# A change to a kernel

A Trainium2 kernel in Tile for eight cores. Each change is traced through the code before it is run; then its result is given, and at the end why.

## The inputs

From the reference program:

~~~python
D_MODEL = 1024
BATCH = 1
SEQ = 512
DEPTH = 1
HEAD_DIM = 64
D_MIX = D_MODEL
NSA_WIDTH = D_MIX // 2
NSA_HEADS = NSA_WIDTH // HEAD_DIM
NSA_KV_HEADS = 2
NSA_GQA = NSA_HEADS // NSA_KV_HEADS
KV_WIDTH = NSA_KV_HEADS * HEAD_DIM
CMP_BLOCK = 32
CMP_STRIDE = 16
CMP_HIDDEN = 2 * HEAD_DIM
SEL_BLOCK = 64
SEL_TOPK = 16
WINDOW = 512
Q_BLOCK = 64
N_BRANCH = 3
RWKV_WIDTH = D_MIX - NSA_WIDTH
RWKV_HEADS = RWKV_WIDTH // HEAD_DIM
DECAY_LORA = 64
AAA_LORA = 64
GATE_LORA = 128
D_FF = 4 * D_MODEL
RMS_EPS = 1e-6
GN_EPS = HEAD_DIM * 1e-5
NEG_BIG = -1e30
FORCED_SCORE = 1e6
NSA_SIZES = (NSA_WIDTH,) + (KV_WIDTH,) * 6 + (NSA_HEADS * N_BRANCH,)
RWKV_SIZES = (RWKV_WIDTH,) * 3 + (DECAY_LORA, AAA_LORA, GATE_LORA)
NSA_COLS = sum(NSA_SIZES)
RWKV_COLS = sum(RWKV_SIZES)
D_IN_PROJ = NSA_COLS + RWKV_COLS
kernel_name = 'hybrid_nsa_rwkv7_layer'
_first_inputs = setup_float32
_narrow_inputs = setup_float32
~~~

The reference program's inputs, by name, type and shape, before any split over the cores:

~~~text
x: bfloat16 [1, 512, 1024]
ln_mix_g: bfloat16 [1, 1024]
w_in: bfloat16 [1, 1024, 3096]
nsa_gate_b: bfloat16 [1, 24]
q_norm_g: bfloat16 [1, 64]
kc_norm_g: bfloat16 [1, 64]
ks_norm_g: bfloat16 [1, 64]
kw_norm_g: bfloat16 [1, 64]
cmp_k_pos: bfloat16 [1, 32, 64]
cmp_k_w1: bfloat16 [1, 2048, 128]
cmp_k_w2: bfloat16 [1, 128, 64]
cmp_v_pos: bfloat16 [1, 32, 64]
cmp_v_w1: bfloat16 [1, 2048, 128]
cmp_v_w2: bfloat16 [1, 128, 64]
rwkv_mu: bfloat16 [1, 1792]
rwkv_w0: bfloat16 [1, 512]
rwkv_w2: bfloat16 [1, 64, 512]
rwkv_a0: bfloat16 [1, 512]
rwkv_a2: bfloat16 [1, 64, 512]
rwkv_g2: bfloat16 [1, 128, 512]
rwkv_k_k: bfloat16 [1, 512]
rwkv_k_a: bfloat16 [1, 512]
rwkv_r_k: bfloat16 [1, 8, 64]
rwkv_lnx_w: bfloat16 [1, 512]
rwkv_lnx_b: bfloat16 [1, 512]
w_out: bfloat16 [1, 1024, 1024]
ln_ffn_g: bfloat16 [1, 1024]
w_ff1: bfloat16 [1, 1024, 4096]
w_ff2: bfloat16 [1, 4096, 1024]
~~~

## The kernel

This version passes the check below. Parts that the changes do not touch are left out, as marked.

~~~python
import numpy as np
import ml_dtypes
import concourse.bass as bass
from concourse import mybir
F32 = mybir.dt.float32
BF = mybir.dt.bfloat16
AF = mybir.ActivationFunctionType
OP = mybir.AluOpType
AX = mybir.AxisListType
T = 512
D = 1024
C1 = -0.5 * float(np.exp(-0.5))
NEG = -1.0e30
EIGHT = ("core_a", "core_b", "hbm")
def input_shard_spec():
    return {
        "nsa_gate_b": (None, EIGHT),
        "rwkv_w0": (None, EIGHT),
        "rwkv_a0": (None, EIGHT),
        "rwkv_w2": (None, None, EIGHT),
        "rwkv_a2": (None, None, EIGHT),
        "rwkv_g2": (None, None, EIGHT),
# ... lines 23 to 30 left out
def _bf16_constants():
    i = np.arange(128)
    ident = np.eye(128)
    half = (i[:, None] // 64 == i[None, :] // 64).astype(np.float64)
    pairmean = half / 64.0
    pairones = half
    center = np.eye(128) - pairmean
    row, col = i[:, None], i[None, :]
    same = row // 16 == col // 16
# ... lines 40 to 44 left out
    parts = [ident, pairmean, pairones, center, up_blk, lo_blk, lo_off, up_strict, up_incl]
    return np.concatenate([np.asarray(p, np.float32) for p in parts], axis=1).astype(ml_dtypes.bfloat16)
def _alibi_tables():
    p = np.arange(128)[:, None]
    s = np.arange(512)[None, :] - 384
    n = np.arange(32)[None, None, :]
    t = np.arange(128)[:, None, None] + 128 * np.arange(4)[None, :, None]
    dc = t - (n * 16 + 31)
    ok = (dc >= 0) & (n < 31)
    full = np.zeros((8, 128, 512 + 128), np.float32)
    for h in range(8):
        m = 2.0 ** -(h + 1)
        full[h, :, :512] = np.where(p >= s, -m * (p - s), NEG)
        full[h, :, 512:] = np.where(ok, -m * dc, NEG).reshape(128, 128)
    return full, ok.astype(np.float32).reshape(128, 128).astype(ml_dtypes.bfloat16)
def kernel(tc, ins, outs):
    nc = tc.nc
# ... lines 62 to 75 left out
    ):
        def bank(tag, bufs, dt=F32, p=128, f=512):
            return ps.tile([p, f], dt, name=tag, tag=tag, bufs=bufs)
        def mm(**kw):
            return bank("mm", 4, **kw)
        def cb(**kw):
            return bank("cb", 4, **kw)
        cst = keep.tile([128, 1152], BF, name="cst")
        tab = keep.tile([128, 640], F32, name="tab")
        valid = keep.tile([128, 4, 32], BF, name="valid")
# ... lines 86 to 93 left out
        wo = keep.tile([128, 8, 1024], BF, name="wo")
        f1 = keep.tile([128, 8, 2048], BF, name="f1")
        f2 = keep.tile([128, 16, 1024], BF, name="f2")
        xres = keep.tile([128, 1024], BF, name="xres")
        mine = keep.tile([128, 2, 4, 128], BF, name="mine")
        va = keep.tile([128, 8], F32, name="va")
        vec = keep.tile([128, 46], F32, name="vec")
        eps = keep.tile([128, 4], F32, name="eps")
        zer = keep.tile([128, 128], BF, name="zer")
        nc.gpsimd.memset(zer[:], 0.0)
        onesb = keep.tile([128, 4], BF, name="onesb")
        nc.gpsimd.memset(onesb[:], 1.0)
        onesf = keep.tile([128, 64], F32, name="onesf")
# ... lines 107 to 113 left out
        warm = sb.tile([128, 512], BF, name="warm", tag="sqy")
        nc.gpsimd.memset(warm[:], 0.5)
        xt_ = [pr.tile([128, 1024], BF, name="x", tag="x", bufs=4) for _ in range(4)]
        xd = ins["x"][0].rearrange("(t p) d -> p t d", p=128)
        gbc = pr.tile([128, 1024], BF, name="gbc")
        wi = ins["w_in"][0].rearrange("(k p) c -> p k c", p=128)
        w_lo = pr.tile([128, 8, 128], BF, name="w_lo")
        w_xg = pr.tile([128, 8, 128], BF, name="w_xg")
        w_kq = pr.tile([128, 8, 2, 64], BF, name="w_kq")
        w_vr = pr.tile([128, 8, 2, 64], BF, name="w_vr")
        w_ks = sb.tile([128, 8, 2, 64], BF, name="w_ks")
        w_kv = sb.tile([128, 8, 2, 64], BF, name="w_kv")
        w_tm = sb.tile([128, 8, 131], BF, name="w_tm")
        R0 = 1304
        ra = pr.tile([8, 128], BF, name="ra")
        rb_ = sb.tile([46, 128], BF, name="rb")
# ... lines 130 to 152 left out
        w2d = sb.tile([128, 2, 64], BF, name="w2d")
        nc.gpsimd.dma_start(out=w2d[0:64, 0, :], in_=ins["rwkv_w2"][0])
        nc.gpsimd.dma_start(out=w2d[64:128, 0, :], in_=ins["rwkv_a2"][0])
        g2 = sb.tile([128, 64], BF, name="g2")
# ... lines 157 to 162 left out
        cw1 = sb.tile([128, 2, 16, 128], BF, name="cw1")
        cw2 = sb.tile([128, 2, 64], BF, name="cw2")
# ... lines 165 to 169 left out
        gb = sb.tile([128, 3], BF, name="gb")
# ... lines 171 to 180 left out
        ss = sb.tile([128, 4], F32, name="ss")
        rsd = sb.tile([128, 4], F32, name="rsd")
        xT = sb.tile([128, 8, 512], BF, name="xT")
        junk = pr.tile([128, 1024], BF, name="junk", bufs=1)
        ENG = mybir.EngineType
        b13 = []
        def proj_tiles2(p, parts, toks):
            for o, ws in parts:
                for t in toks:
                    i = t % 2
                    for k in range(8):
                        for p0, w in ws:
                            m = w.shape[-1]
                            nc.tensor.matmul(p[p0 : p0 + m, o + i * 128 : o + i * 128 + 128], lhsT=w[:, k, :], rhs=xT[:, k, t * 128 : t * 128 + 128], start=(k == 0), stop=(k == 7))
        def proj13(hf, toks):
            proj_tiles2(b13[hf], ((0, [(0, w_lo)]), (256, [(0, w_kq[:].rearrange("p k a c -> p k (a c)"))])), toks)
# ... lines 197 to 199 left out
        for _ in range(14):
            nc.tensor.matmul(pwm[:], lhsT=warm[:, 0:128], rhs=warm[:], start=True, stop=True)
        for t in range(4):
            nc.scalar.activation(junk[:], xt_[t][:], AF.Square, accum_out=ss[:, t : t + 1])
            nc.gpsimd.tensor_scalar(out=ss[:, t : t + 1], in0=ss[:, t : t + 1], scalar1=1.0 / D, scalar2=1e-6, op0=OP.mult, op1=OP.add)
            last_pow = nc.gpsimd.tensor_tensor(out=rsd[:, t : t + 1], in0=ss[:, t : t + 1], in1=eps[:, 2:3], op=OP.pow)
            nc.vector.scalar_tensor_tensor(out=xt_[t][:], in0=xt_[t][:], scalar=rsd[:, t : t + 1], in1=gbc[:], op0=OP.mult, op1=OP.mult)
        nc.gpsimd.tensor_copy(w2d[:, 1, :], w2d[:, 0, :])
        b13.append(mm())
        b13.append(mm())
        for t in range(4):
            pt = cb(dt=BF, f=1024)
# ... lines 212 to 226 left out
        omu = keep.tile([128, 4], F32, name="omu")
        nc.vector.tensor_scalar(out=omu[:], in0=va[:, 0:4], scalar1=-1.0, scalar2=1.0, op0=OP.mult, op1=OP.add)
        gs = keep.tile([128, 4], F32, name="gs")
        nc.gpsimd.memset(gs[0:64, 0:2], 0.5)
        nc.vector.tensor_scalar(out=gs[64:128, 0:1], in0=va[64:128, 5:6], scalar1=0.5, scalar2=None, op0=OP.mult)
        nc.vector.tensor_scalar(out=gs[64:128, 1:2], in0=va[64:128, 5:6], scalar1=-0.5, scalar2=1.0, op0=OP.mult, op1=OP.add)
        hb = keep.tile([128, 2], F32, name="hb")
        nc.vector.tensor_scalar(out=hb[:], in0=va[:, 6:8], scalar1=0.5, scalar2=None, op0=OP.mult)
# ... lines 235 to 238 left out
        def rdma(**kw):
            i1 = nc.gpsimd.dma_start(**kw)
            tc.add_manual_dep(i1.ins, last_pow.ins.name, nosync(), reason="after the norms")
# ... lines 242 to 251 left out
        for nm, pool in (("z3", pr), ("z4", pr), ("z1", sb), ("z2", sb)):
            zs[nm] = pool.tile([128, 512], F32, name=nm)
        bnd = pr.tile([128, 4], F32, name="bnd")
        def shift_mix(p, n0, n, rows, j, nm, prev=None):
            z = zs[nm][rows]
            nc.scalar.activation(z[:, n0 : n0 + n], p, AF.Identity, scale=omu[rows, j : j + 1])
            nc.vector.scalar_tensor_tensor(out=z[:, n0 + 1 : n0 + n], in0=p[:, 0 : n - 1], scalar=va[rows, j : j + 1], in1=z[:, n0 + 1 : n0 + n], op0=OP.mult, op1=OP.add)
            if prev is not None:
                nc.vector.scalar_tensor_tensor(out=z[:, n0 : n0 + 1], in0=prev, scalar=va[rows, j : j + 1], in1=z[:, n0 : n0 + 1], op0=OP.mult, op1=OP.add)
            return z[:, n0 : n0 + n]
        f32t = lambda nm, p=128, pool=pr: pool.tile([p, 512], F32, name=nm)
        lo = pr.tile([128, 512], BF, name="lo")
        thw, tha, e2, ea = (f32t(n) for n in ("thw", "tha", "e2", "ea"))
        gf, tg_ = tha, zs["z4"]
        sg = sb.tile([128, 512], BF, name="sg")
        ones = pr.tile([128, 256], F32, name="ones")
        nc.gpsimd.memset(ones[:], 1.0)
        Ls = pr.tile([128, 513], F32, name="Ls")
        nc.gpsimd.memset(Ls[:, 0:1], 0.0)
        wst = sb.tile([64, 4], F32, name="wst")
        sqk = pr.tile([128, 512], BF, name="sqk")
        ssk = pr.tile([128, 4], F32, name="ssk")
        rsk = pr.tile([128, 4], F32, name="rsk")
        bk = sb.tile([128, 4, 128], BF, name="bk")
        ar = sb.tile([128, 4, 2, 128], BF, name="ar")
        vb = pr.tile([128, 512], BF, name="vb")
        vt = sb.tile([128, 4, 64], BF, name="vt")
        bkt = sb.tile([128, 4, 128], BF, name="bkt")
        tanhs = []
        c4 = lambda ap: ap.rearrange("p (c t) -> p c t", t=128)
        def window(ap, n):
            return bass.AP(tensor=ap.tensor, offset=ap.offset, ap=[list(ap.ap[0]), [128, 2], [1, n]])
        d1 = pr.tile([128, 4, 129], F32, name="d1")
        qf = sb.tile([128, 512], F32, name="qf")
        def head_a(hf):
# ... lines 287 to 293 left out
            z3 = shift_mix(pb_[:, 0:256], s, 256, slice(0, 128), 2, "z3", bnd[:, 0:1] if hf else None)
            tanhs.append(nc.scalar.activation(lo[0:64, hs], z3[0:64], AF.Tanh))
            nc.vector.tensor_copy(lo[64:128, hs], z3[64:128])
            z1 = shift_mix(pb_[0:64, 256:512], s, 256, slice(0, 64), 0, "z1", bnd[0:64, 1:2] if hf else None)
            nc.scalar.activation(sqk[0:64, hs], z1, AF.Square, scale=va[0:64, 4:5])
            nc.gpsimd.tensor_copy(zs["z1"][64:128, hs], z1)
            pwa, pab = cb(), cb()
            nc.tensor.matmul(pwa[:, 0:256], lhsT=w2d[0:64].rearrange("p a c -> p (a c)"), rhs=lo[0:64, hs], start=True, stop=True)
            nc.tensor.matmul(pab[:, 0:256], lhsT=w2d[64:128].rearrange("p a c -> p (a c)"), rhs=lo[64:128, hs], start=True, stop=True)
            tanhs.append(nc.scalar.activation(thw[:, hs], pwa[:, 0:256], AF.Tanh, scale=0.5, bias=hb[:, 0:1]))
            tanhs.append(nc.scalar.activation(tha[:, hs], pab[:, 0:256], AF.Tanh, scale=0.5, bias=hb[:, 1:2]))
        def head_a2(hf):
            s = 256 * hf
            cs = slice(2 * hf, 2 * hf + 2)
            psk = cb()
            for i in range(2):
                nc.tensor.matmul(psk[:, i : i + 1], lhsT=sqk[0:64, s + i * 128 : s + i * 128 + 128], rhs=pairones[0:64, 0:1], start=True, stop=True)
            nc.vector.tensor_scalar(out=ssk[:, cs], in0=psk[:, 0:2], scalar1=1e-24, scalar2=None, op0=OP.max)
            nc.gpsimd.tensor_tensor(out=rsk[:, cs], in0=ssk[:, cs], in1=eps[:, 2:4], op=OP.pow)
        prks = {}
        def head_b1(hf):
            s = 256 * hf
            hs = slice(s, s + 256)
            cs = slice(2 * hf, 2 * hf + 2)
            z1 = zs["z1"][:, hs]
            dg = pr.tile([128, 2, 128], F32, name="dg", bufs=2)
            nc.vector.tensor_tensor(out=dg[:], in0=ident.unsqueeze(1).broadcast_to([128, 2, 128]), in1=rsk[:, cs].unsqueeze(2).broadcast_to([128, 2, 128]), op=OP.mult)
            prk = cb()
            nc.tensor.matmul(prk[0:64, 0:256], lhsT=onesf[:], rhs=dg[:].rearrange("p a t -> p (a t)"), start=True, stop=True)
            prks[hf] = prk
        def head_b2(hf):
# ... lines 325 to 328 left out
            prk = prks[hf]
            nc.vector.tensor_tensor_scan(out=Ls[:, 1 + s : 257 + s], data0=thw[:, hs], data1=ones[:], initial=Ls[:, s : s + 1] if hf else 0.0, op0=OP.add, op1=OP.add)
            mid = c4(Ls[:, 1 + s : 257 + s])[:, :, 63:64]
            nc.vector.tensor_tensor(out=d1[:, cs, :], in0=window(Ls[:, s : s + 257], 129), in1=mid.broadcast_to([128, 2, 129]), op=OP.subtract)
            nc.scalar.activation(e2[:, hs], d1[:, cs, 1:129], AF.Exp, scale=-C1)
            nc.scalar.activation(ea[0:64, hs], d1[0:64, cs, 0:128], AF.Exp, scale=C1)
            nc.scalar.activation(ea[64:128, hs], d1[64:128, cs, 1:129], AF.Exp, scale=C1)
            nc.gpsimd.tensor_scalar(out=gf[:, hs], in0=tha[:, hs], scalar1=gs[:, 0:1], scalar2=gs[:, 1:2], op0=OP.mult, op1=OP.add)
            nc.vector.tensor_tensor(out=gf[:, hs], in0=gf[:, hs], in1=e2[:, hs], op=OP.mult)
            nc.vector.scalar_tensor_tensor(out=z1[0:64], in0=z1[0:64], scalar=va[0:64, 4:5], in1=prk[0:64, 0:256], op0=OP.mult, op1=OP.mult)
# ... lines 339 to 341 left out
        def r_part(hf):
            s = 256 * hf
            hs = slice(s, s + 256)
            cs = slice(2 * hf, 2 * hf + 2)
            z2 = zs["z2"][:, hs]
            nc.vector.tensor_tensor(out=ar[64:128, cs, 1, :], in0=c4(z2[64:128]), in1=c4(ea[64:128, hs]), op=OP.mult)
            nc.scalar.copy(ar[0:64, cs, 1, :], ar[64:128, cs, 1, :])
        i64 = ident[0:64, 0:64]
        v2 = lambda ap: ap.rearrange("p (c a) -> p c a", c=2)
        def evac(dst, src, eng):
            if eng == 0:
                nc.vector.tensor_copy(dst, src)
            else:
                nc.scalar.copy(dst, src)
# ... lines 356 to 358 left out
        def tl(name, *shape):
            tag = {"ee20": "q40", "ee21": "q41", "ee40": "q80", "ee41": "q81", "ee0": "q20", "ee1": "q21", "xa10": "s10", "xa11": "s11", "xa20": "s20", "xa21": "s21", "xa30": "s30", "xa31": "s31"}.get(name, name)
            return md.tile([128, *shape], BF, name=name, tag=tag)
        sqn = {"q2": 0, "q4": 1, "q8": 0, "ee2": 0, "ee4": 1}
        def squares(h, src, name, want=(0, 1)):
            dst = tl(name + str(h.i), 2, 2, 128)
            p = cb()
            for i in range(2):
                for a in want:
                    nc.tensor.matmul(p[:, i * 256 + a * 128 : i * 256 + a * 128 + 128], lhsT=src(i, 1 - a), rhs=src(i, a), start=True, stop=True)
            pv_ = p[:].rearrange("p (c a t) -> p c a t", c=2, a=2)
            if len(want) == 2:
                evac(dst[:], pv_, (sqn[name] + h.i + 1) % 2)
            else:
                evac(dst[:, :, want[0], :], pv_[:, :, want[0], :], (sqn[name] + h.i + 1) % 2)
            return dst
        def apply(h, lhs, rhs, name, add=True):
            dst = tl(name + str(h.i), 2, 128)
            p = cb()
            for i in range(2):
                o = p[:, i * 128 : i * 128 + 128]
                nc.tensor.matmul(o, lhsT=lhs(i), rhs=rhs[:, i], start=True, stop=True)
            pv_ = p[:, 0:256].rearrange("p (c t) -> p c t", c=2)
            if add:
                nc.vector.tensor_tensor(out=dst[:], in0=pv_, in1=rhs[:], op=OP.add)
            else:
                nc.vector.tensor_copy(dst[:], pv_)
            return dst
        def s_pre(h):
            pt = cb()
            for i in range(2):
                c = 2 * h.i + i
                nc.tensor.matmul(pt[:, 128 + i * 128 : 256 + i * 128], lhsT=bk[:, c, :], rhs=ident, start=True, stop=True)
                nc.tensor.matmul(pt[:, i * 64 : i * 64 + 64], lhsT=vb[0:64, c * 128 : c * 128 + 128], rhs=center[0:64, 0:64], start=True, stop=True)
            cs = slice(2 * h.i, 2 * h.i + 2)
            nc.scalar.copy(vt[:, cs], v2(pt[:, 0:128]))
            nc.scalar.copy(bkt[:, cs], v2(pt[:, 128:384]))
        def s_mats(h):
            h.dd, h.oo, h.ak, h.rk, h.rb = (tl(n + str(h.i), 2, k * 128) for n, k in (("dd", 2), ("oo", 1), ("ak", 1), ("rk", 1), ("rb", 1)))
            pA = cb()
            for i in range(2):
                c = 2 * h.i + i
                nc.tensor.matmul(pA[:, i * 128 : i * 128 + 128], lhsT=bk[0:64, c], rhs=ar[0:64, c, 0], start=True, stop=True)
                nc.tensor.matmul(pA[:, 256 + i * 128 : 384 + i * 128], lhsT=ar[0:64, c, 0], rhs=bk[0:64, c], start=True, stop=True)
            nc.vector.tensor_tensor(out=h.dd[:].rearrange("p a (c t) -> p a c t", c=2), in0=pA[:].rearrange("p (a c t) -> p a c t", a=2, c=2), in1=m_dd.rearrange("p (a t) -> p a t", a=2).unsqueeze(2).broadcast_to([128, 2, 2, 128]), op=OP.mult)
            nc.scalar.copy(h.oo[:], v2(pA[:, 256:512]))
            nc.gpsimd.tensor_tensor(out=h.oo[:], in0=h.oo[:], in1=m_off.unsqueeze(1).broadcast_to([128, 2, 128]), op=OP.mult)
        def s_mats2(h):
            pB, pC = cb(), cb()
            for i in range(2):
                c = 2 * h.i + i
                nc.tensor.matmul(pB[:, i * 256 : i * 256 + 256], lhsT=bk[64:128, c], rhs=ar[64:128, c].rearrange("p a t -> p (a t)"), start=True, stop=True)
                nc.tensor.matmul(pC[:, i * 128 : i * 128 + 128], lhsT=bk[0:64, c], rhs=ar[0:64, c, 1], start=True, stop=True)
            raw = md.tile([128, 3, 2, 128], BF, name="raw", bufs=2)
            nc.scalar.copy(raw[:, 0:2], pB[:].rearrange("p (c a t) -> p a c t", c=2, a=2))
            nc.scalar.copy(raw[:, 2], v2(pC[:, 0:256]))
            bc = lambda m: m.unsqueeze(1).broadcast_to([128, 2, 128])
            nc.gpsimd.tensor_tensor(out=h.ak[:], in0=raw[:, 0], in1=bc(m_us), op=OP.mult)
            nc.gpsimd.tensor_tensor(out=h.rb[:], in0=raw[:, 2], in1=bc(m_ui), op=OP.mult)
            nc.gpsimd.tensor_tensor(out=h.rk[:], in0=raw[:, 1], in1=bc(m_ui), op=OP.mult)
        def s_q2(h):
            h.q2 = squares(h, lambda i, a: h.dd[:, 1 - a, i * 128 : i * 128 + 128], "q2")
            h.s1 = tl("s1" + str(h.i), 2, 128)
            nc.gpsimd.tensor_tensor(out=h.s1[:], in0=v2(h.dd[:, 0]), in1=ident.unsqueeze(1).broadcast_to([128, 2, 128]), op=OP.add)
        def s_xr(h):
            h.xr = tl("xr" + str(h.i), 2, 128)
            p = cb()
            for i in range(2):
                c = 2 * h.i + i
                nc.tensor.matmul(p[:, i * 128 : i * 128 + 64], lhsT=ar[0:64, c, 0], rhs=i64, start=True, stop=True)
                nc.tensor.matmul(p[:, i * 128 + 64 : i * 128 + 128], lhsT=h.ak[:, i], rhs=vt[:, c], start=True, stop=True)
            nc.scalar.copy(h.xr[:], v2(p[:, 0:256]))
        def s_q4(h):
            h.q4 = squares(h, lambda i, a: h.q2[:, i, a], "q4")
            h.s2 = apply(h, lambda i: h.q2[:, i, 0], h.s1, "s2")
        def s_q8(h):
            h.q8 = squares(h, lambda i, a: h.q4[:, i, a], "q8", want=(0,))
            h.s3 = apply(h, lambda i: h.q4[:, i, 0], h.s2, "s3")
        def s_s4(h):
            h.s4 = apply(h, lambda i: h.q8[:, i, 0], h.s3, "s4")
        def s_ee(h):
            h.ee = tl("ee" + str(h.i), 2, 2, 128)
            p = cb()
            for i in range(2):
                nc.tensor.matmul(p[:, i * 256 : i * 256 + 128], lhsT=h.s4[:, i], rhs=h.oo[:, i], start=True, stop=True)
                nc.tensor.matmul(p[:, i * 256 + 128 : i * 256 + 256], lhsT=h.oo[:, i], rhs=h.s4[:, i], start=True, stop=True)
            evac(h.ee[:], p[:].rearrange("p (c a t) -> p c a t", c=2, a=2), h.i)
            h.x1 = apply(h, lambda i: h.s4[:, i], h.xr, "xa1", add=False)
        def s_ee2(h):
            h.ee2 = squares(h, lambda i, a: h.ee[:, i, a], "ee2")
            h.x2 = apply(h, lambda i: h.ee[:, i, 1], h.x1, "xa2")
        def s_ee4(h):
            h.ee4 = squares(h, lambda i, a: h.ee2[:, i, a], "ee4", want=(1,))
            h.x3 = apply(h, lambda i: h.ee2[:, i, 1], h.x2, "xa3")
        def s_xf(h):
            h.xf = apply(h, lambda i: h.ee4[:, i, 1], h.x3, "xa4")
        qt = md.tile([64, 4, 128], BF, name="qt")
        hw = md.tile([64, 3, 64], F32, name="hw")
        gt = md.tile([64, 2, 64], BF, name="gt")
        ms = md.tile([64, 4, 64], BF, name="ms")
        def s_state(h):
            cset = (0, 1) if h.i == 0 else (2,)
            pG = cb()
            for n_, c in enumerate(cset):
                i = c - 2 * h.i
                o = pG[0:64, n_ * 64 : n_ * 64 + 64]
                nc.tensor.matmul(o, lhsT=bkt[:, c, 0:64], rhs=h.xf[:, i, 64:128], start=True, stop=False)
                nc.tensor.matmul(o, lhsT=bkt[:, c, 64:128], rhs=vt[:, c], start=False, stop=True)
                if c > 0:
                    o = pG[0:64, 128:192]
                    nc.tensor.matmul(o, lhsT=h.xf[:, i, 0:64], rhs=bkt[:, c, 0:64], start=True, stop=False)
                    nc.tensor.matmul(o, lhsT=i64, rhs=i64, start=False, stop=True)
            nc.scalar.copy(gt[:, h.i], pG[0:64, 128:192])
            n = len(cset)
            c0 = cset[0]
            nc.vector.tensor_tensor(out=hw[:, c0 : c0 + n], in0=pG[0:64, 0 : n * 64].rearrange("p (c v) -> p c v", c=n), in1=wst[:, c0 : c0 + n].unsqueeze(2).broadcast_to([64, n, 64]), op=OP.mult)
            if h.i == 0:
                nc.vector.tensor_copy(ms[:, 1], hw[:, 0])
            pQ = cb()
            for i in range(2):
                c = 2 * h.i + i
                o = pQ[0:64, i * 128 : i * 128 + 128]
                nc.tensor.matmul(o, lhsT=h.xf[:, i, 0:64], rhs=h.rb[:, i], start=True, stop=False)
                nc.tensor.matmul(o, lhsT=i64, rhs=ar[0:64, c, 1], start=False, stop=True)
            nc.scalar.copy(qt[:, 2 * h.i : 2 * h.i + 2], v2(pQ[0:64, 0:256]))
        def s_state2(h):
            c = 1 + h.i
            pm = cb()
            nc.tensor.matmul(pm[0:64, 0:64], lhsT=gt[:, c - 1], rhs=ms[:, c], start=True, stop=True)
            nc.vector.scalar_tensor_tensor(out=ms[:, c + 1], in0=pm[0:64, 0:64], scalar=wst[:, c : c + 1], in1=hw[:, c], op0=OP.mult, op1=OP.add)
        gg = md.tile([64, 512], F32, name="gg", tag="w_ks")
        gw = md.tile([64, 512], F32, name="gw", tag="gbc")
        rk = md.tile([128, 512], BF, name="rk", tag="vb")
        bv = md.tile([64, 512], F32, name="bv", tag="e2")
        sqy = md.tile([128, 512], BF, name="sqy", tag="sqy")
        rsy = md.tile([64, 512], F32, name="rsy", tag="junk")
        z2 = zs["z2"]
        def s_gate():
            pg = cb()
            nc.tensor.matmul(pg[0:64, :], lhsT=g2[:], rhs=sg[:], start=True, stop=True)
            nc.scalar.copy(gg[:], pg[0:64, :])
            nc.gpsimd.tensor_tensor(out=c4(rk[64:128]), in0=ar[64:128, :, 1, :], in1=bk[64:128], op=OP.mult)
            pb = cb()
            nc.tensor.matmul(pb[0:64, :], lhsT=rkm[64:128], rhs=rk[64:128], start=True, stop=True)
            nc.vector.tensor_tensor(out=bv[:], in0=pb[0:64, :], in1=z2[0:64], op=OP.mult)
            nc.gpsimd.tensor_scalar(out=bv[:], in0=bv[:], scalar1=vec[0:64, 1:2], scalar2=None, op0=OP.add)
            nc.gpsimd.tensor_tensor(out=bv[:], in0=bv[:], in1=gg[:], op=OP.mult)
            nc.gpsimd.tensor_scalar(out=gw[:], in0=gg[:], scalar1=vec[0:64, 0:1], scalar2=None, op0=OP.mult)
        def s_out(h):
            hs = slice(256 * h.i, 256 * h.i + 256)
            cs = slice(2 * h.i, 2 * h.i + 2)
            pY = cb()
            for i in range(2):
                c = 2 * h.i + i
                o = pY[0:64, i * 128 : i * 128 + 128]
                nc.tensor.matmul(o, lhsT=vt[:, c], rhs=h.rk[:, i], start=True, stop=False)
                nc.tensor.matmul(o, lhsT=h.xf[:, i, 64:128], rhs=h.rb[:, i], start=False, stop=(c == 0))
                if c > 0:
                    nc.tensor.matmul(o, lhsT=ms[:, c], rhs=qt[:, c], start=False, stop=True)
            nc.scalar.activation(sqy[0:64, hs], pY[0:64, 0:256], AF.Square)
            nc.vector.tensor_tensor(out=gw[:, hs], in0=pY[0:64, 0:256], in1=gw[:, hs], op=OP.mult)
        def s_out2(h):
            hs = slice(256 * h.i, 256 * h.i + 256)
            cs = slice(2 * h.i, 2 * h.i + 2)
            pvr = cb()
            nc.tensor.matmul(pvr[0:64, 0:256], lhsT=pairmean[0:64, 0:64], rhs=sqy[0:64, hs], start=True, stop=True)
            rsqrt_into(rsy[:, hs], pvr[0:64, 0:256], eps[0:64, 1:2])
            nc.vector.tensor_tensor(out=rsy[:, hs], in0=rsy[:, hs], in1=gw[:, hs], op=OP.mult)
            nc.vector.tensor_tensor(out=mine[64:128, 0, cs, :], in0=c4(rsy[:, hs]), in1=c4(bv[:, hs]), op=OP.add)
            nc.vector.tensor_copy(mine[64:128, 1, cs, :], mine[64:128, 0, cs, :])
        hv[0].i, hv[1].i = 0, 1
        h0, h1 = hv
        wv = lambda w: w[:].rearrange("p k a c -> p k (a c)")
        fillers = []
        def fill(n):
            for _ in range(n):
                if fillers:
                    fillers.pop(0)()
        def drain_to(mark):
            while mark not in done and fillers:
                fillers.pop(0)()
        done = set()
        late = {}
        def rsqrt_into(dst, src, bias, scale=1.0):
            i1 = nc.scalar.activation(dst, src, AF.Ln, scale=scale, bias=bias)
            tc.add_manual_dep(i1.ins, pre.ins.name, nosync(), reason="table order")
            nc.scalar.activation(dst, dst, AF.Exp, scale=-0.5)
        def add_project(w, after, mark):
            box = []
            def step(k):
                if k == 0:
                    box.append(mm())
                p = box[0]
                nc.tensor.matmul(p[:], lhsT=w[:, k, :], rhs=xT[:, k, :], start=(k == 0), stop=(k == 7))
                if k == 7:
                    late[mark] = lambda: after(p)
                    done.add(mark)
            fillers.extend((lambda k=k: step(k)) for k in range(8))
        kf = sb.tile([128, 512], F32, name="kf", tag="z3")
        kcs = md.tile([128, 2, 8, 34], BF, name="kcs")
        vsw = sb.tile([128, 4, 128], BF, name="vsw")
        gl = sb.tile([128, 4, 3], F32, name="gl")
        def after_ks(p):
            nc.scalar.copy(kf[:], p[:])
        def after_vr(p):
            shift_mix(p[:], 0, 512, slice(0, 128), 1, "z2")
            nc.gpsimd.tensor_copy(vb[0:64, :], zs["z2"][0:64])
        def after_kv(p):
            for j in range(2):
                src = p[64 * j : 64 * j + 64].rearrange("p (n a u) -> p u a n", a=8, u=2)
                nc.scalar.copy(kcs[0:64, j, :, 1:33], src[:, 0])
                nc.vector.tensor_copy(kcs[64:128, j, :, 1:33], src[:, 1])
        def after_xg(p):
            shift_mix(p[:], 0, 512, slice(0, 128), 3, "z4")
            z4 = zs["z4"]
            nc.gpsimd.tensor_scalar(out=z4[:], in0=z4[:], scalar1=-1.0, scalar2=80.0, op0=OP.mult, op1=OP.min)
            nc.scalar.activation(z4[:], z4[:], AF.Exp)
            nc.scalar.activation(z4[:], z4[:], AF.Ln, bias=1.0)
            nc.scalar.activation(sg[:], z4[:], AF.Exp, scale=-1.0)
        def add_values():
            box = {}
            def step(t, k0):
                if t % 2 == 0 and k0 == 0:
                    box[t // 2] = mm()
                p = box[t // 2]
                o = p[:, (t % 2) * 131 : (t % 2) * 131 + 131]
                for k in (k0, k0 + 1):
                    nc.tensor.matmul(o, lhsT=xT[:, k, t * 128 : t * 128 + 128], rhs=w_tm[:, k, :], start=(k == 0), stop=(k == 7))
                if t % 2 and k0 == 6:
                    pv_ = p[:, 0:262].rearrange("p (t n) -> p t n", t=2)
                    ts_ = slice(t - 1, t + 1)
                    nc.scalar.copy(vsw[:, ts_], pv_[:, :, 0:128])
                    nc.vector.tensor_tensor(out=gl[:, ts_], in0=pv_[:, :, 128:131], in1=gb[:].unsqueeze(1).broadcast_to([128, 2, 3]), op=OP.add)
                    if t == 3:
                        nc.vector.tensor_scalar(out=gl[:], in0=gl[:], scalar1=-40.0, scalar2=None, op0=OP.max)
                        nc.scalar.activation(gl[:], gl[:], AF.Exp, scale=-1.0)
                        nc.vector.tensor_scalar(out=gl[:], in0=gl[:], scalar1=1.0, scalar2=None, op0=OP.add)
            fillers.extend((lambda t=t, k=k: step(t, k)) for t in range(4) for k in range(0, 8, 2))
        nrm = {}
        def norm_sq(p, rows, name):
            sq = sb.tile([128, 512], BF, name=name + "_sq", tag={"qn": "lo", "kn": "kn_sq"}[name])
            nc.gpsimd.tensor_tensor(out=sq[rows], in0=p[rows], in1=p[rows], op=OP.mult)
            nrm[name] = sq
        def head_norm(p, rows, gvec, name):
            sq = nrm[name]
            pm_ = mm()
            nc.tensor.matmul(pm_[rows], lhsT=pairmean[rows, rows], rhs=sq[rows], start=True, stop=True)
            rs = sb.tile([128, 512], F32, name=name + "_rs", tag={"qn": "w_kq", "kn": "w_lo"}[name])
            rsqrt_into(rs[rows], pm_[rows], eps[rows, 0:1])
            o = sb.tile([128, 512], BF, name=name)
            nc.vector.scalar_tensor_tensor(out=o[rows], in0=p[rows], scalar=gvec[rows], in1=rs[rows], op0=OP.mult, op1=OP.mult)
            return o
        U = [(3, 0), (3, 1), (2, 0), (2, 1), (1, 0), (1, 1), (0, 0), (0, 1)]
        hy = md.tile([128, 2, 31], F32, name="hy")
        hh = md.tile([128, 2, 31], BF, name="hh")
        vcm = md.tile([32, 64], BF, name="vcm")
        sqc = md.tile([64, 31], BF, name="sqc")
        rsc = md.tile([64, 31], F32, name="rsc")
        kcn = md.tile([64, 32], BF, name="kcn")
        hx = md.tile([128, 2, 31], F32, name="hx")
        hb2 = md.tile([128, 2], F32, name="hb2")
        cbx = {}
        def add_compress():
            def step(j, a0):
                if j == 0 and a0 == 0:
                    cbx["ph"] = mm()
                    nc.tensor.matmul(cbx["ph"][:, 0:66], lhsT=zer[:], rhs=cst[:, 0:66], start=True, stop=False)
                ph = cbx["ph"]
                for a in range(a0, a0 + 4):
                    u = 0 if a < 8 else 1
                    nc.tensor.matmul(ph[:, j * 33 + u : j * 33 + u + 32], lhsT=cw1[:, j, a, :], rhs=kcs[:, j, a % 8, 2 * u : 2 * u + 32], start=False, stop=(j == 1 and a == 15))
            fillers.extend((lambda j=j, a=a: step(j, a)) for j in range(2) for a in range(0, 16, 4))
        def compress_gelu():
            ph = cbx["ph"]
            phv = ph[:, 0:66].rearrange("p (j n) -> p j n", j=2)
            nc.scalar.copy(hb2[:], phv[:, :, 0])
            nc.vector.tensor_tensor(out=hb2[:], in0=phv[:, :, 32], in1=hb2[:], op=OP.add)
            nc.vector.tensor_tensor(out=hx[:], in0=phv[:, :, 1:32], in1=hb2[:].unsqueeze(2).broadcast_to([128, 2, 31]), op=OP.add)
            nc.vector.tensor_tensor(out=hy[:], in0=hx[:], in1=hx[:], op=OP.mult)
            nc.vector.tensor_scalar(out=hy[:], in0=hy[:], scalar1=0.044715, scalar2=1.0, op0=OP.mult, op1=OP.add)
            nc.vector.scalar_tensor_tensor(out=hy[:], in0=hy[:], scalar=-2.0 * float(np.sqrt(2.0 / np.pi)), in1=hx[:], op0=OP.mult, op1=OP.mult)
            nc.vector.tensor_scalar(out=hy[:], in0=hy[:], scalar1=60.0, scalar2=None, op0=OP.min)
            nc.scalar.activation(hy[:], hy[:], AF.Exp)
            nc.vector.tensor_scalar(out=hy[:], in0=hy[:], scalar1=1.0, scalar2=None, op0=OP.add)
            nc.vector.reciprocal(hy[:], hy[:])
            nc.vector.tensor_tensor(out=hh[:], in0=hx[:], in1=hy[:], op=OP.mult)
        def compress_b():
            ph = cbx["ph"]
            pk, pk2 = ph[:, 128:256], ph[:, 256:320]
            nc.tensor.matmul(pk[0:64, 0:31], lhsT=cw2[:, 0], rhs=hh[:, 0], start=True, stop=True)
            nc.tensor.matmul(pk[0:31, 64:128], lhsT=hh[:, 1], rhs=cw2[:, 1], start=True, stop=True)
            nc.scalar.copy(vcm[0:31], pk[0:31, 64:128])
            nc.scalar.activation(sqc[:], pk[0:64, 0:31], AF.Square)
        def compress_c():
            ph = cbx["ph"]
            pk, pk2 = ph[:, 128:256], ph[:, 256:320]
            nc.tensor.matmul(pk2[0:64, 0:31], lhsT=pairmean[0:64, 0:64], rhs=sqc[:], start=True, stop=True)
            rsqrt_into(rsc[:], pk2[0:64, 0:31], eps[0:64, 0:1])
            nc.gpsimd.memset(kcn[:], 0.0)
            nc.vector.scalar_tensor_tensor(out=kcn[:, 0:31], in0=pk[0:64, 0:31], scalar=vec[0:64, 5:6], in1=rsc[:], op0=OP.mult, op1=OP.mult)
        den = md.tile([128, 4, 3], F32, name="den")
        wg = md.tile([128, 4, 3], F32, name="wg")
        pOs = []
        def get_pO():
            if not pOs:
                pOs.append(mm())
                nc.tensor.matmul(pOs[0][:], lhsT=zer[:], rhs=cst[:, 0:512], start=True, stop=False)
            return pOs[0]
        def busy(n, stop=False):
            nc.tensor.matmul(get_pO()[64:128, 0:n], lhsT=zer[:, 0:64], rhs=cst[:, 0:n], start=False, stop=stop)
        pes = {}
        def unit_a(t, b):
            n = 128 * (t + 1)
            h0 = b * 64
            pS = mm()
            nc.tensor.matmul(pS[:, 0:n], lhsT=qn[h0 : h0 + 64, t * 128 : t * 128 + 128], rhs=kn[h0 : h0 + 64, 0:n], start=True, stop=True)
            sS = md.tile([128, 512], F32, name="sS", tag="x", bufs=4)
            nm = md.tile([128, 1], F32, name="nm", bufs=4)
            nc.vector.tensor_tensor_reduce(out=sS[:, 0:n], in0=pS[:, 0:n], in1=tab[:, 512 - n : 512], scale=-1.0, scalar=3.0e38, op0=OP.add, op1=OP.min, accum_out=nm[:])
            pe = md.tile([128, 512], BF, name="pe", bufs=4)
            wc = wg[:, t, b + 1 : b + 2]
            nc.scalar.activation(pe[:, 0:n], sS[:, 0:n], AF.Exp, scale=-1.0, bias=nm[:], accum_out=den[:, t, b + 1 : b + 2])
            nc.vector.tensor_tensor(out=wc, in0=den[:, t, b + 1 : b + 2], in1=gl[:, t, b + 1 : b + 2], op=OP.mult)
            nc.vector.reciprocal(wc, wc)
            nc.vector.tensor_scalar(out=pe[:, 0:n], in0=pe[:, 0:n], scalar1=wc, scalar2=None, op0=OP.mult)
            pes[(t, b)] = pe
        def unit_b(t, b):
            pe = pes[(t, b)]
            n = 128 * (t + 1)
            h0 = b * 64
            pT = cb(dt=BF, f=1024)
            for j in range(t + 1):
                nc.tensor.transpose(pT[:, j * 128 : j * 128 + 128], pe[:, j * 128 : j * 128 + 128], ident)
            pTs = md.tile([128, 512], BF, name="pTs", bufs=3)
            evac(pTs[:, 0:n], pT[:, 0:n], 1 - b)
            pes[(t, b)] = pTs
        def unit_c(t, b):
            h0 = b * 64
            pTs = pes[(t, b)]
            pO = get_pO()
            for j in range(t + 1):
                nc.tensor.matmul(pO[0:64, t * 128 : t * 128 + 128], lhsT=vsw[:, j, h0 : h0 + 64], rhs=pTs[:, j * 128 : j * 128 + 128], start=False, stop=((t, b) == U[-1]))
        def cmp_attn():
            psc = cb()
            for t in range(4):
                nc.tensor.matmul(psc[:, t * 32 : t * 32 + 32], lhsT=qn[0:64, t * 128 : t * 128 + 128], rhs=kcn[:], start=True, stop=True)
            sc = md.tile([128, 4, 32], F32, name="sc")
            nc.vector.tensor_tensor(out=sc[:], in0=psc[:, 0:128].rearrange("p (t n) -> p t n", t=4), in1=tab[:, 512:640].rearrange("p (t n) -> p t n", t=4), op=OP.add)
            mx = md.tile([128, 4], F32, name="mx")
            nc.vector.tensor_reduce(out=mx[:], in_=sc[:], axis=AX.X, op=OP.max)
            nc.vector.tensor_tensor(out=sc[:], in0=sc[:], in1=mx[:].unsqueeze(2).broadcast_to([128, 4, 32]), op=OP.subtract)
            nc.scalar.activation(sc[:], sc[:], AF.Exp)
            nc.vector.tensor_reduce(out=den[:, :, 0], in_=sc[:, :, 0:31], axis=AX.X, op=OP.add)
            nc.vector.tensor_tensor(out=wg[:, :, 0], in0=den[:, :, 0], in1=gl[:, :, 0], op=OP.mult)
            nc.vector.reciprocal(wg[:, :, 0], wg[:, :, 0])
            nc.vector.tensor_tensor(out=sc[:], in0=sc[:], in1=valid[:], op=OP.mult)
            pc = md.tile([128, 4, 32], BF, name="pc")
            nc.vector.tensor_tensor(out=pc[:], in0=sc[:], in1=wg[:, :, 0:1].broadcast_to([128, 4, 32]), op=OP.mult)
            cbx["pc"] = pc
        def cmp_attn2():
            pc = cbx["pc"]
            pct = cb(dt=BF, f=1024)
            for t in range(4):
                nc.tensor.transpose(pct[0:32, t * 128 : t * 128 + 128], pc[:, t, :], ident)
            pcs = md.tile([128, 512], BF, name="pcs", tag="sqk")
            nc.scalar.copy(pcs[0:32], pct[0:32, 0:512])
            cbx["pcs"] = pcs
        def cmp_attn3():
            pcs = cbx["pcs"]
            pO = get_pO()
            for t in range(4):
                nc.tensor.matmul(pO[0:64, t * 128 : t * 128 + 128], lhsT=vcm[0:31], rhs=pcs[0:31, t * 128 : t * 128 + 128], start=False, stop=False)
        pe_region = tc.manual_schedule(engines={ENG.PE})
        pe_region.__enter__()
        upper, full = slice(64, 128), slice(0, 128)
        head_a(0)
        add_project(wv(w_ks), after_ks, "ks")
        add_project(wv(w_vr), after_vr, "vr")
        add_project(wv(w_kv), after_kv, "kv")
        add_values()
        add_project(w_xg[:], after_xg, "xg")
        fill(4)
        head_a2(0)
        fill(2)
        head_a(1)
        fill(3)
        head_b1(0)
        head_b2(0)
        fill(2)
        head_a2(1)
        pre = nc.scalar.preload_act_table_set("natural_log_exp_and_others")
        for ti in tanhs:
            tc.add_manual_dep(pre.ins, ti.ins.name, nosync(), reason="table order")
        fill(5)
        head_b1(1)
        head_b2(1)
        late["ks"]()
        for hf in range(2):
            nc.scalar.copy(qf[64:128, 256 * hf : 256 * hf + 256], b13[hf][64:128, 256:512])
        s_mats(h0)
        norm_sq(kf, full, "kn")
        norm_sq(qf, upper, "qn")
        late["vr"]()
        fill(4)
        s_q2(h0)
        fill(2)
        pv = mm(dt=BF, f=64)
        nc.tensor.transpose(pv[:, 0:46], rb_[:], ident[0:46, 0:46])
        nc.scalar.copy(vec[:], pv[:, 0:46])
        pv4 = vec[:, 14:46].rearrange("p (j u a) -> p u j a", j=2, u=2)
        nc.gpsimd.tensor_copy(kcs[:, :, :, 0], pv4[:, 0])
        nc.gpsimd.tensor_copy(kcs[:, :, :, 33], pv4[:, 1])
        gq = keep.tile([128, 1], F32, name="gq")
        nc.gpsimd.tensor_scalar(out=gq[:], in0=vec[:, 3:4], scalar1=0.125, scalar2=None, op0=OP.mult)
        rkm = keep.tile([128, 64], BF, name="rkm")
        nc.gpsimd.tensor_copy(rkm[:], vec[:, 2:3].broadcast_to([128, 64]))
        s_mats(h1)
        fill(2)
        kn = head_norm(kf, full, vec[:, 4:5], "kn")
        r_part(0)
        r_part(1)
        s_q4(h0)
        fill(2)
        drain_to("kv")
        late["kv"]()
        s_q2(h1)
        qn = head_norm(qf, upper, gq[:, 0:1], "qn")
        nc.gpsimd.tensor_copy(qn[0:64], qn[64:128])
        fill(2)
        s_pre(h0)
        s_q8(h0)
        fill(3)
        s_q4(h1)
        fill(3)
        s_mats2(h0)
        s_s4(h0)
        drain_to("xg")
        add_compress()
        pipe = [("a", 0), ("a", 1), ("a", 2)]
        for u in range(8):
            pipe.append(("b", u))
            if u + 3 < 8:
                pipe.append(("a", u + 3))
            pipe.append(("c", u))
        def att(n=1):
            for _ in range(n):
                if pipe:
                    k, u = pipe.pop(0)
                    {"a": unit_a, "b": unit_b, "c": unit_c}[k](*U[u])
        s_q8(h1)
        att()
        s_pre(h1)
        fill(2)
        s_xr(h0)
        s_mats2(h1)
        s_ee(h0)
        fill(2)
        att()
        s_s4(h1)
        s_xr(h1)
        fill(2)
        s_ee2(h0)
        att()
        fill(2)
        s_ee(h1)
        late["xg"]()
        att()
        compress_gelu()
        s_ee4(h0)
        att(2)
        s_ee2(h1)
        att()
        s_xf(h0)
        att()
        compress_b()
        att()
        for c in range(3):
            a, b = Ls[0:64, c * 128 + 64 : c * 128 + 65], Ls[0:64, c * 128 + 192 : c * 128 + 193]
            nc.vector.tensor_tensor(out=wst[:, c : c + 1], in0=b, in1=a, op=OP.subtract)
        nc.scalar.activation(wst[:, 0:3], wst[:, 0:3], AF.Exp, scale=C1)
        s_ee4(h1)
        att()
        s_state(h0)
        compress_c()
        att(2)
        s_xf(h1)
        s_state2(h0)
        s_gate()
        att(2)
        s_state(h1)
        cmp_attn()
        att()
        s_out(h0)
        s_state2(h1)
        att()
        s_out2(h0)
        s_out(h1)
        cmp_attn2()
        att(2)
        s_out2(h1)
        cmp_attn3()
        busy(512, True)
        att(22)
        pe_region.__exit__(None, None, None)
        pO = pOs[0]
        nc.scalar.copy(mine[0:64, 0], c4(pO[0:64, :]))
        nc.vector.tensor_copy(mine[0:64, 1], c4(pO[0:64, :]))
        front_cm.__exit__(None, None, None)
        with tc.sbuf_pool(name="late", bufs=1, reuse_waits="tile") as lt:
            yr = lt.tile([128, 8, 128], BF, name="yr")
            with tc.collective(replica_groups=G8, shared_outs=[yr[:]], sems=1) as cc:
                (recv,) = cc.sems
                n = cc.remote_dma_broadcast_einops(yr[:], mine[:].rearrange("p a b t -> p (a b) t"), remote_sem=recv, rearrange="R p S f -> S p R f")
                cc.wait_inc(recv, n, acquire=[yr[:]])
            x1t = lt.tile([128, 8, 128], BF, name="x1t")
            x1b = lt.tile([128, 8, 128], BF, name="x1b")
            sqx = lt.tile([128, 8, 128], BF, name="sqx")
            x1h = lt.tile([128, 1024], F32, name="x1h")
            sx = lt.tile([128, 4], F32, name="sx")
            for h in range(2):
                p = mm()
                for m in range(4):
                    ms_ = slice((4 * h + m) * 128, (4 * h + m) * 128 + 128)
                    o = p[:, m * 128 : m * 128 + 128]
                    for r in range(8):
                        nc.tensor.matmul(o, lhsT=wo[:, r, ms_], rhs=yr[:, r, :], start=(r == 0), stop=False)
                    nc.tensor.matmul(o, lhsT=xres[:, ms_], rhs=ident, start=False, stop=True)
                m4 = slice(4 * h, 4 * h + 4)
                nc.vector.tensor_tensor(out=x1t[:, m4], in0=c4(p[:]), in1=vec[:, 6 + 4 * h : 10 + 4 * h].unsqueeze(2).broadcast_to([128, 4, 128]), op=OP.mult)
                nc.scalar.copy(x1b[:, m4], c4(p[:]))
                nc.scalar.activation(sqx[:, m4], c4(p[:]), AF.Square)
            hid = lt.tile([128, 16, 128], BF, name="hid")
            for m4 in range(4):
                p = mm()
                for m in range(4):
                    for k in range(8):
                        c0 = (m4 * 4 + m) * 128
                        nc.tensor.matmul(p[:, m * 128 : m * 128 + 128], lhsT=f1[:, k, c0 : c0 + 128], rhs=x1t[:, k, :], start=(k == 0), stop=(k == 7))
                rl = lt.tile([128, 512], F32, name="rl", bufs=2)
                nc.scalar.activation(rl[:], p[:], AF.Relu)
                nc.vector.tensor_tensor(out=hid[:, m4 * 4 : m4 * 4 + 4, :], in0=c4(rl[:]), in1=c4(p[:]), op=OP.mult)
                if m4 == 0:
# ... lines 901 to 905 left out
                    for k in range(8):
                        nc.tensor.matmul(pss[:, 0:1], lhsT=sqx[:, k, :], rhs=onesb[:, 0:1], start=(k == 0), stop=(k == 7))
                    nc.vector.tensor_scalar(out=sx[:, 1:2], in0=pss[:, 0:1], scalar1=1.0 / D, scalar2=1e-6, op0=OP.mult, op1=OP.add)
                    nc.vector.reciprocal(sx[:, 2:3], sx[:, 1:2])
            NP, W = 4, 256
            part = lt.tile([128, NP, W], BF, name="part")
            every = lt.tile([128, NP, 8, W], BF, name="every")
            fin = lt.tile([128, NP, 4, W], BF, name="fin")
            outv = out[0].rearrange("(g p) d -> p g d", p=128)
            for h in range(NP):
                p = mm()
                hs = slice(h * W, h * W + W)
                for k in range(16):
                    nc.tensor.matmul(p[:, 0:W], lhsT=hid[:, k, :], rhs=f2[:, k, hs], start=(k == 0), stop=(k == 15))
                nc.vector.scalar_tensor_tensor(out=part[:, h, :], in0=p[:, 0:W], scalar=sx[:, 2:3], in1=x1h[:, hs], op0=OP.mult, op1=OP.add)
                with tc.collective(replica_groups=G8, shared_outs=[every[:, h]], sems=1) as cc:
                    (recv,) = cc.sems
                    n = cc.remote_dma_broadcast_einops(every[:, h], part[:, h], remote_sem=recv, repeat="R p f -> S p R f")
                    cc.wait_inc(recv, n, acquire=[every[:, h]])
                ev = every[:, h].rearrange("p (a g) f -> p g a f", a=2)
                nc.vector.tensor_tensor(out=fin[:, h], in0=ev[:, :, 0, :], in1=ev[:, :, 1, :], op=OP.add)
                nc.sync.dma_start(out=outv[:, :, hs], in_=fin[:, h])
~~~

## The check

Each version is built for the chip and then run in the instruction-level simulator with its race detector on. The run must end, and the outputs must be finite and agree with the reference within bounds. A version can fail by a data race, a semaphore race, a deadlock, NaN or inf, wrong values, a read of memory that it has not written, or a refusal by the build. The simulator fills memory that was never written with NaN and refuses most reads of bytes that still belong to an earlier tile. Tile gives a tile its slot at its first write; tiles of one tag take their slots in the order in which the code first writes them, while other ready work may be reordered; a deadlock over slots is found when the kernel is built.

## Change 1, to the kernel above

~~~diff
--- before.py
+++ after.py
@@ -634,12 +634,13 @@
             nc.scalar.copy(hb2[:], phv[:, :, 0])
             nc.vector.tensor_tensor(out=hb2[:], in0=phv[:, :, 32], in1=hb2[:], op=OP.add)
             nc.vector.tensor_tensor(out=hx[:], in0=phv[:, :, 1:32], in1=hb2[:].unsqueeze(2).broadcast_to([128, 2, 31]), op=OP.add)
-            nc.vector.tensor_tensor(out=hy[:], in0=hx[:], in1=hx[:], op=OP.mult)
-            nc.vector.tensor_scalar(out=hy[:], in0=hy[:], scalar1=0.044715, scalar2=1.0, op0=OP.mult, op1=OP.add)
-            nc.vector.scalar_tensor_tensor(out=hy[:], in0=hy[:], scalar=-2.0 * float(np.sqrt(2.0 / np.pi)), in1=hx[:], op0=OP.mult, op1=OP.mult)
-            nc.vector.tensor_scalar(out=hy[:], in0=hy[:], scalar1=60.0, scalar2=None, op0=OP.min)
-            nc.scalar.activation(hy[:], hy[:], AF.Exp)
-            nc.vector.tensor_scalar(out=hy[:], in0=hy[:], scalar1=1.0, scalar2=None, op0=OP.add)
+            gelu_c = 2.0 * float(np.sqrt(2.0 / np.pi))
+            nc.gpsimd.tensor_tensor(out=hy[:], in0=hx[:], in1=hx[:], op=OP.mult)
+            nc.gpsimd.tensor_scalar(out=hy[:], in0=hy[:], scalar1=0.044715, scalar2=1.0, op0=OP.mult, op1=OP.add)
+            nc.gpsimd.tensor_tensor(out=hy[:], in0=hy[:], in1=hx[:], op=OP.mult)
+            nc.gpsimd.tensor_scalar(out=hy[:], in0=hy[:], scalar1=-60.0 / gelu_c, scalar2=None, op0=OP.max)
+            nc.scalar.activation(hy[:], hy[:], AF.Exp, scale=-gelu_c)
+            nc.gpsimd.tensor_scalar(out=hy[:], in0=hy[:], scalar1=1.0, scalar2=None, op0=OP.add)
             nc.vector.reciprocal(hy[:], hy[:])
             nc.vector.tensor_tensor(out=hh[:], in0=hx[:], in1=hy[:], op=OP.mult)
         def compress_b():
@@ -697,7 +698,7 @@
             pTs = pes[(t, b)]
             pO = get_pO()
             for j in range(t + 1):
-                nc.tensor.matmul(pO[0:64, t * 128 : t * 128 + 128], lhsT=vsw[:, j, h0 : h0 + 64], rhs=pTs[:, j * 128 : j * 128 + 128], start=False, stop=((t, b) == U[-1]))
+                nc.tensor.matmul(pO[0:64, t * 128 : t * 128 + 128], lhsT=vsw[:, j, h0 : h0 + 64], rhs=pTs[:, j * 128 : j * 128 + 128], start=False, stop=False)
         def cmp_attn():
             psc = cb()
             for t in range(4):
@@ -727,7 +728,18 @@
             pcs = cbx["pcs"]
             pO = get_pO()
             for t in range(4):
-                nc.tensor.matmul(pO[0:64, t * 128 : t * 128 + 128], lhsT=vcm[0:31], rhs=pcs[0:31, t * 128 : t * 128 + 128], start=False, stop=False)
+                nc.tensor.matmul(pO[0:64, t * 128 : t * 128 + 128], lhsT=vcm[0:31], rhs=pcs[0:31, t * 128 : t * 128 + 128], start=False, stop=(t == 3))
+        pipe = [("a", 0), ("a", 1), ("a", 2)]
+        for u in range(8):
+            pipe.append(("b", u))
+            if u + 3 < 8:
+                pipe.append(("a", u + 3))
+            pipe.append(("c", u))
+        def att(n=1):
+            for _ in range(n):
+                if pipe:
+                    k, u = pipe.pop(0)
+                    {"a": unit_a, "b": unit_b, "c": unit_c}[k](*U[u])
         pe_region = tc.manual_schedule(engines={ENG.PE})
         pe_region.__enter__()
         upper, full = slice(64, 128), slice(0, 128)
@@ -791,20 +803,11 @@
         s_q4(h1)
         fill(3)
         s_mats2(h0)
+        att()
         s_s4(h0)
         drain_to("xg")
+        late["xg"]()
         add_compress()
-        pipe = [("a", 0), ("a", 1), ("a", 2)]
-        for u in range(8):
-            pipe.append(("b", u))
-            if u + 3 < 8:
-                pipe.append(("a", u + 3))
-            pipe.append(("c", u))
-        def att(n=1):
-            for _ in range(n):
-                if pipe:
-                    k, u = pipe.pop(0)
-                    {"a": unit_a, "b": unit_b, "c": unit_c}[k](*U[u])
         s_q8(h1)
         att()
         s_pre(h1)
@@ -817,48 +820,47 @@
         s_s4(h1)
         s_xr(h1)
         fill(2)
+        att()
         s_ee2(h0)
         att()
         fill(2)
         s_ee(h1)
-        late["xg"]()
         att()
         compress_gelu()
         s_ee4(h0)
         att(2)
         s_ee2(h1)
-        att()
+        att(2)
         s_xf(h0)
-        att()
-        compress_b()
-        att()
+        att(2)
         for c in range(3):
             a, b = Ls[0:64, c * 128 + 64 : c * 128 + 65], Ls[0:64, c * 128 + 192 : c * 128 + 193]
             nc.vector.tensor_tensor(out=wst[:, c : c + 1], in0=b, in1=a, op=OP.subtract)
         nc.scalar.activation(wst[:, 0:3], wst[:, 0:3], AF.Exp, scale=C1)
         s_ee4(h1)
-        att()
+        compress_b()
+        att(2)
         s_state(h0)
-        compress_c()
         att(2)
         s_xf(h1)
         s_state2(h0)
+        compress_c()
         s_gate()
         att(2)
         s_state(h1)
-        cmp_attn()
         att()
         s_out(h0)
         s_state2(h1)
+        cmp_attn()
         att()
         s_out2(h0)
         s_out(h1)
+        att(3)
+        s_out2(h1)
         cmp_attn2()
-        att(2)
-        s_out2(h1)
+        att(22)
         cmp_attn3()
         busy(512, True)
-        att(22)
         pe_region.__exit__(None, None, None)
         pO = pOs[0]
         nc.scalar.copy(mine[0:64, 0], c4(pO[0:64, :]))
~~~

### Trace

1. The diff, hunk by hunk.
 - `compress_gelu`: the `hy` chain moves from Vector to GpSimd. The constant is split into `-60.0 / gelu_c` under `OP.max` and `scale=-gelu_c` in the Exp. Tiles: `hx`, `hy` (SBUF, [128,2,31]).
 - `unit_c`: `stop` becomes False. `cmp_attn3`: `stop=(t == 3)`. Both concern the `pO` bank.
 - `pipe` and `att` are defined earlier, before the manual PE region.
 - A new `att()` stands between `s_mats2(h0)` and `s_s4(h0)`. `late["xg"]()` moves to just after `drain_to("xg")`.
 - An `att()` is added before `s_ee2(h0)`, and several counts change.
 - `compress_b`, `compress_c`, `cmp_attn` and `cmp_attn2` move later. The remaining units run before `cmp_attn3` and `busy(512, True)`.

2. The GELU hunk. Does the algebra hold? Let u = (0.044715·hx² + 1)·hx and c = `gelu_c`. Before, the Exp argument was min(-c·u, 60). Now it is -c·max(u, -60/c), which is min(-c·u, 60), the same value. `hx` and `hy` are `md.tile` in SBUF, so no GpSimd operand is in PSUM; the reads of `phv` stay on Scalar and Vector. The Trainium skill page on GPSIMD warns that consecutive Pool instructions are not a barrier between Q7 cores, but only for partitions that another core wrote. Every operand here keeps its partition, and the waits between engines come from the tile dependencies. This closes.

3. The `stop` flags. `pO` is opened by `lhsT=zer[:], rhs=cst[:, 0:512], start=True`, which covers all 128 rows and 512 columns. All later matmuls use `start=False`, so order only permutes the sum. The last writes are `cmp_attn3` with t = 3, then `busy(512, True)` on rows 64 to 127. The Trainium skill page on PSUM states that `last_mm` has no observable effect on hardware. The order is also consistent: no accumulate on rows 0 to 63 follows the t = 3 write.

4. `pipe` length is 3 + 8 + 5 + 8 = 24. That is 23, and `att(22)` takes the last one. All units run before `cmp_attn3`. The order inside the pipe is unchanged, so `pes` is written before each use.

5. The new early `att()`. It pops `("a", 0)`, and `U[0]` is (3, 0), so it runs `unit_a(3, 0)`. Its reads are `qn[0:64, 384:512]`, `kn[0:64, 0:512]`, `tab`, and `gl[:, 3, 1:2]` in `in1=gl[:, t, b + 1 : b + 2]`. `kn` and `qn` come from the earlier `head_norm` calls, and `nc.gpsimd.tensor_copy(qn[0:64], qn[64:128])` fills the lower half. Is `gl[:, 3]` written by then?

6. The writer of `gl` is a filler inside `add_values`. The queue holds ks as fillers 1 to 8, vr 9 to 16, kv 17 to 24, values 25 to 40 (four steps per t) and xg 41 to 48. `gl[:, ts_]` is written only under `if t % 2 and k0 == 6`: for t = 1 at filler 32, covering `gl[:, 0:2]`, and for t = 3 at filler 40, covering `gl[:, 2:4]`. The clamp, the Exp and the +1 also run at filler 40.

7. Fillers popped, in code order: `fill(4)` 4, `fill(2)` 6, `fill(3)` 9, `fill(2)` 11, `fill(5)` 16. Mark vr falls at 16, and `late["vr"]()` follows it, which agrees with the passing code. Then `fill(4)` 20, `fill(2)` 22, `fill(2)` after `s_mats(h1)` 24, `fill(2)` after `s_q4(h0)` 26. `drain_to("kv")` finds kv done at 24 and adds none. `fill(2)` gives 28, `fill(3)` after `s_q8(h0)` 31, `fill(3)` after `s_q4(h1)` 34. The new `att()` therefore runs with 34 popped: ten value steps, namely t = 0 and t = 1 whole and two steps of t = 2. Filler 40 is popped only in `drain_to("xg")`, after `s_s4(h0)`.

8. So `unit_a(3, 0)` reads `gl[:, 3, 1:2]` before any instruction in code order writes those bytes. Can scheduling save it? The tile dependencies follow traced order: the later write of `gl[:, 2:4]` is a write after this read and must wait for it. No reordering puts the value first. Could another printed line write `gl`? Only the `tensor_tensor` and the three in-place operations in `add_values` do, and its tag is its own name. In the old code the first `att()` came after `drain_to("xg")`, where all 48 fillers had run. The omitted lines of `head_a` and `head_b2` are unseen and are not assumed to pop fillers.

9. The consequence: `wc` = `den` times an unwritten word, which the simulator fills with NaN. `reciprocal` and the multiply into `pe[:, 0:512]` would carry it through `pT`, `pTs` and `pO` into `mine`. The read of unwritten memory comes first.

10. The `mm` slots, since a deadlock would be found at build. At the early `att()` the half-filled values bank for t = 2, 3 is open. `pS` takes another of the four `mm` slots and is released by the `tensor_tensor_reduce`. That Vector operation needs `pS` and `tab`, not the values bank. The gated multiply has no producer of `gl` to await in traced order, so no cycle forms. Later `ph` and `pO` hold two slots and the `pS` tiles use the other two.

11. The remaining moves. The fills after `add_compress` are 2 + 2 + 2 + 2 = 8, so `ph` is complete before `compress_gelu`. `late["xg"]()` follows its drain, and `sg` is ready before `s_gate`. `compress_b` follows `hh`; `compress_c` follows `sqc`; `cmp_attn` follows `kcn`; `cmp_attn3` follows `pcs` and `vcm`. `wst` is still written before `s_state(h0)`. No fault arises here.

12. Weighing. The GELU rewrite, the stop flags and the slot counts close. The early `att()` is certain on every schedule: with 34 fillers popped and the write at filler 40, `gl[:, 3, 1]` is read while never written. The build has no printed reason to stop first. The forecast is a failure on a read of unwritten memory, with NaN as its immediate trace if the simulator names the value instead of the read.

Verdict before the run: it reads memory that it has not written, or goes out of bounds (chance of passing: 3 in 100).

### Result

The version read memory that it had not written, or went out of bounds.

~~~text
concourse.bass_interp.WorkerFailure: Worker process crashed during simulation: 1 (exit code 1), 2 (exit code 1), 3 (exit code 1), 4 (exit code 1), 5 (exit code 1), 6 (exit code 1), 7 (exit code 1), 8 (exit code 1)
Worker 1 raised RuntimeError: Attempt to read data for sbuf tensor gl_404 (id: 84) accessed memory that's uninitialized
(The other workers' errors are in this exception's `raised`, and on stderr.)
~~~

## Trying a fix

Steps 5 to 8 found this fault. The message's `gl_404` is the tile `gl`, here read as `gl[:, 3, 1:2]` by the early `att()` with 34 fillers popped and its write at filler 40. That `att()` must follow `drain_to("xg")`, the first printed line that pops filler 40.

~~~diff
--- before.py
+++ after.py
@@ -804,7 +804,7 @@
         fill(3)
         s_mats2(h0)
-        att()
         s_s4(h0)
         drain_to("xg")
+        att()
         late["xg"]()
         add_compress()
~~~

After the drain all 48 fillers have been traced, so every part of `gl` has its writer before `unit_a(3, 0)`. The pipe order and the 24 units stay as they were. At the moved call only the xg bank and `pS` need `mm` slots, and `ph` opens later. The remaining risk is a second fault in the moved compress steps or the `stop` flags that the first one hid; steps 3, 10 and 11 find none. Chance of passing: 88 in 100.

The patched version passed the check.

The run confirms that the moved `att()` cures the fault; the patched version was not run on a chip. It gives up issuing `unit_a(3, 0)` ahead of `s_s4(h0)` and of the eight xg steps. "must follow `drain_to("xg")`" is too strong: a `fill(6)` before the early `att()` also reaches filler 40. The other hunks passed together, so none is proven alone.

## Why change 1 failed

Tile takes dependencies from traced order: a read traced before every write of its bytes stays first, and the writes wait for it. In the passing kernel the first `att()` stood after `drain_to("xg")`, with all 48 fillers popped, which protected the gate read in `unit_a`.

A chip would be harmed: `wc` would be built from whatever bytes lay in that slot, giving wrong gates (not run).

The trace in hindsight. Steps 6 to 8 decided it, and they hold. A recount gives the same 34, 40 and 48, 24 pipe entries with 23 taken before `att(22)`, and 8 fills for the 8 compress steps. The result settles the doubt of step 8 about the left-out lines of `head_a` and `head_b2`: nothing there filled `gl` in time. It also settles step 9's order, since the refused read was reported, not NaN. The trace named no second fault, and the other changes of steps 2, 3 and 11 remain in the patched version, which passed the simulator.

To carry over. When a change moves a consumer ahead of a drain or a fill of a hand-interleaved filler queue, count the fillers popped by that point and compare with the filler that writes each tile slice the consumer reads. Tile takes dependencies from traced order and cannot move a later write before an earlier read of its bytes.
